# A change to a kernel

A Trainium2 kernel in raw Bass. Each change is traced through the code before it is run; then its result is given, and at the end why.

## The inputs

From the reference program:

~~~python
D_MODEL = 1024
BATCH = 1
SEQ = 1024
DEPTH = 2
DEC_BATCH = 8
DEC_SEQ = 8
PAST_LEN = 1024
PAGE_SIZE = 128
N_SB_LAYERS = (DEPTH + 1) // 2
N_RET_LAYERS = DEPTH // 2
H_A = 8
HD_A = 64
W_A = H_A * HD_A
SB_BIAS_INIT = -6.0
H_B = 4
DK_B = 128
DV_B = 128
F_B = H_B * DK_B
W_B = H_B * DV_B
H_C = 4
DK_C = 256
DV_C = 512
QK_C = H_C * DK_C
W_C = H_C * DV_C
W_EVEN_IN = 4 * W_A + 2 * F_B + 2 * W_B
W_EVEN_MIX = W_A + W_B
W_ODD_IN = 2 * QK_C + 2 * W_C
SPLITS_EVEN = (W_A, 2 * W_A, 3 * W_A, 4 * W_A, 4 * W_A + F_B, 4 * W_A + 2 * F_B, 4 * W_A + 2 * F_B + W_B)
SPLITS_ODD = (QK_C, 2 * QK_C, 2 * QK_C + W_C)
Q_BLOCK = 128
HGRN_CHUNK = 64
RET_CHUNK = 128
ROPE_BASE = 10000.0
NORM_EPS = 1e-6
kernel_name = 'stickbreak_hgrn2_retention_decoder_step'
_drawn_inputs = setup_inputs
def setup_inputs(seed: int = 0) -> dict:
    key = jax.random.key(seed)
    ks = jax.random.split(key, 17)
    f32 = jnp.float32
    n_pages = PAST_LEN // PAGE_SIZE
    n_used = DEC_BATCH * n_pages
    n_pool = (5 * n_used + 3) // 4
    nrm = jax.random.normal
    x_prompt = nrm(ks[0], (BATCH, SEQ, D_MODEL), f32)
    x_sample = nrm(ks[1], (DEC_BATCH, DEC_SEQ, D_MODEL), f32)
    cache_k = nrm(ks[2], (N_SB_LAYERS, n_pool, PAGE_SIZE, H_A, HD_A), f32)
    cache_v = nrm(ks[3], (N_SB_LAYERS, n_pool, PAGE_SIZE, H_A, HD_A), f32)
    page_table = jax.random.permutation(ks[4], n_pool)[:n_used].reshape(DEC_BATCH, n_pages).astype(jnp.int32)
    state_hgrn = 0.5 * nrm(ks[5], (N_SB_LAYERS, DEC_BATCH, H_B, DK_B, DV_B), f32)
    state_ret = 0.5 * nrm(ks[6], (N_RET_LAYERS, DEC_BATCH, H_C, DK_C, DV_C), f32)
    norm_g = 1.0 + 0.1 * nrm(ks[7], (DEPTH, D_MODEL), f32)
    w_in_even = nrm(ks[8], (N_SB_LAYERS, D_MODEL, W_EVEN_IN), f32) * D_MODEL ** -0.5
    w_out_even = nrm(ks[9], (N_SB_LAYERS, W_EVEN_MIX, D_MODEL), f32) * W_EVEN_MIX ** -0.5
    q_norm_g = 1.0 + 0.1 * nrm(ks[10], (N_SB_LAYERS, HD_A), f32)
    k_norm_g = 1.0 + 0.1 * nrm(ks[11], (N_SB_LAYERS, HD_A), f32)
    sb_logit_bias = SB_BIAS_INIT + 0.1 * nrm(ks[16], (N_SB_LAYERS, H_A), f32)
    hgrn_lower_bounds = 0.5 * nrm(ks[12], (N_SB_LAYERS + 1, F_B), f32)
    hgrn_out_norm_g = 1.0 + 0.1 * nrm(ks[13], (N_SB_LAYERS, DV_B), f32)
    w_in_odd = nrm(ks[14], (N_RET_LAYERS, D_MODEL, W_ODD_IN), f32) * D_MODEL ** -0.5
    w_out_odd = nrm(ks[15], (N_RET_LAYERS, W_C, D_MODEL), f32) * W_C ** -0.5
    return {'x_prompt': x_prompt, 'x_sample': x_sample, 'cache_k': cache_k, 'cache_v': cache_v,
            'page_table': page_table, 'state_hgrn': state_hgrn, 'state_ret': state_ret,
            'norm_g': norm_g, 'w_in_even': w_in_even, 'w_out_even': w_out_even,
            'q_norm_g': q_norm_g, 'k_norm_g': k_norm_g, 'sb_logit_bias': sb_logit_bias,
            'hgrn_lower_bounds': hgrn_lower_bounds,
            'hgrn_out_norm_g': hgrn_out_norm_g, 'w_in_odd': w_in_odd, 'w_out_odd': w_out_odd}
def setup_inputs(seed=0):
    import zlib
    import numpy as np
    out = dict(_drawn_inputs(seed))
    spreads = {}
    factors = {'q_norm_g': 64.0, 'sb_logit_bias': 64.0, 'cache_k': 8.0, 'cache_v': 8.0}
    for name, (base, spread) in spreads.items():
        noise = np.random.default_rng([zlib.crc32(name.encode()), seed]).standard_normal(out[name].shape)
        drawn = base * np.exp(spread * noise) if base else spread * noise
        out[name] = __import__('jax').numpy.asarray(drawn.astype(out[name].dtype))
    for name, factor in factors.items():
        out[name] = (out[name] * factor).astype(out[name].dtype)
    return out
~~~

## The kernel

This version passes the check below. Parts that the changes do not touch are left out, as marked.

~~~python
from contextlib import ExitStack, contextmanager
from dataclasses import dataclass
import numpy as np
import concourse.bass as bass
from concourse import mybir
F32 = mybir.dt.float32
F32R = mybir.dt.float32r
I32 = mybir.dt.int32
ACT = mybir.ActivationFunctionType
ALU = mybir.AluOpType
AX_X = mybir.AxisListType.X
P = 128
D = 1024
KD = D // P
TP = 1024
NS, LS = 8, 8
TS = NS * LS
T = TP + TS
NT = TP // P + 1
HA, DA = 8, 64
WA = HA * DA
HB, DB = 4, 128
WB = HB * DB
HC, DK, DV = 4, 256, 512
# ... lines 25 to 44 left out
def by_head(x):
    full = x.rearrange("f t -> (f t)")
    nr = x.shape[0] // (HC * P)
    prompt = full[0:x.shape[0] * TP].rearrange("(h p c r t) -> h p c r t", p=P, h=HC, r=nr, t=P)
# ... lines 49 to 60 left out
NX = 4
LEFT_FM = 16 * (3 * 4 + 8) // 2 + 16
_held = {}
@dataclass
class OutFirst:
    mix_fm: object
    weight: object
# ... lines 68 to 77 stand in the diff
        self.qk_in, self.v_in = [sem(f"qk_in{i}") for i in range(self.NQ)], [sem(f"v_in{i}") for i in range(self.NV)]
        self.smp_qk, self.smp_v, self.raw_in = sem("smp_qk"), sem("smp_v"), [sem(f"raw_in{r}") for r in range(DV // P)]
# ... lines 80 to 86 stand in the diff
    def in_retention(self):
        qk, v = DK // P * P, DV
        steps = lambda x: x.rearrange("p (n j t) -> p n j t", n=self.NQ, t=P)
        q, k = steps(self.at(0, 3 * qk)), steps(self.at(3 * qk, 3 * qk))
        v = self.at(6 * qk, 3 * DV).rearrange("p (n v) -> p n v", n=self.NV)
# ... lines 92 to 98 stand in the diff
        return q, k, v, decay, q_dec, ident, scm, v_s, s1, qd, qd_s
    def load(self, sp):
        q_fm, k_fm, v_tm, tables, weight = self.of
        q, k, v, decay, q_dec, ident, _, v_s, s1, _, _ = self.in_retention()
# ... lines 103 to 105 left out
        for n in range(3):
            for dst, src in ((q, q_fm), (k, k_fm)):
                sp.dma_start(dst[:, n], by_head(src)[0][0, :, n]).then_inc(self.qk_in[n], 16)
            sp.dma_start(v[:, n], v_tm[n * P:n * P + P, 0:DV]).then_inc(self.v_in[n], 16)
            if n == 0:
                for dst, src in zip(self.samples(s1), (q_fm, k_fm)):
                    sp.dma_start(dst, by_head(src)[1].rearrange("h p j t -> p h j t")).then_inc(self.smp_qk, 16)
                sp.dma_start(v_s, v_tm[TP:T].rearrange("t (h n) -> t h n", n=DV)).then_inc(self.smp_v, 16)
        sp.dma_start(flat(q_dec), tables[:, 5 * P:9 * P]).then_inc(self.q_dec_in, 16)
        for r in range(2):
            sp.dma_start(self.raw[:, r, :], weight[r * P:r * P + P, :]).then_inc(self.raw_in[r], 16)
    def samples(self, s1):
        return (s1[:, j, :].rearrange("p (h j t) -> p h j t", h=HC, t=TS) for j in range(2))
def project_in(nc, tag, *args):
    _held[tag] = args
def project_in_now(nc, tag, ahead, x_of, gain_dram, weight, segments, consts, qk_gain_dram=None):
    with nc.cleanup_on_exit(), ExitStack() as ctx:
# ... lines 123 to 129 stand in the diff
        h_lo = sb("h_lo", [P, KD, T], F32R)
        nx = NX if even else 2
        x_in = ahead.x_in if even else ahead.in_projection()[3]
# ... lines 133 to 136 left out
        gain = sb("gain", [P, KD])
# ... lines 138 to 144 left out
        if even:
            stage_fm, negative = ahead.stage_fm, _held["negative"]
# ... lines 147 to 154 left out
        else:
# ... lines 156 to 158 left out
            flat = lambda x: x.rearrange("p s c n -> p (s c n)").rearrange("p (c n) -> p c n", n=D)
            stage_tm = shared[:, 0:ntm].rearrange("p (s n) -> p s n", s=NSTAGE)
            rot = shared[:, ntm:ntm + nrot].rearrange("p (s n) -> p s n", s=4)
            mix = shared[:, 0:2 * KD * P].rearrange("p (s c n) -> p s c n", s=2, c=KD)
# ... lines 163 to 177 stand in the diff
        turned, hi_done, lo_done = sem("turned"), sem("hi"), sem("lo")
        raw_in = [sem("raw0"), sem("raw1")]
# ... lines 180 to 184 left out
        left_tm = [sem(f"left_tm{i}") for i in range(NSTAGE)] if even else ahead.left_tm
        left_fm = ahead.left_fm if even else [sem("left_fm0"), sem("left_fm1")]
# ... lines 187 to 190 left out
        NCONST = 16 * (4 if even else 2)
# ... lines 192 to 206 left out
        def split_by(c):
            return (odd_split if c % 2 else even_split), c // 2 + 1
        def o_bank(t, n):
            return bank[2 * (t % 3) + n]
# ... lines 211 to 219 left out
        def _(sp):
            def load_consts():
                sp.dma_start(ident[:], consts["ident"]).then_inc(const_in, 16)
                sp.dma_start(gain[:], gain_dram, allow_slow_non_contiguous=True).then_inc(const_in, 16)
            def load_raw(b, half):
                sp.dma_start(raw[:, half, :, :], w_rows[:, 4 * half:4 * half + 4, b * WBLK:(b + 1) * WBLK]).then_inc(raw_in[half], 16)
            if even:
                load_consts()
                for i in range(2):
                    sp.dma_start(qk_gain[:, i, :], qk_gain_dram[i].to_broadcast([P, DA])).then_inc(const_in, 16)
# ... lines 230 to 236 left out
                        sp.wait_ge(w_split, t - 2)
                        load_raw(1, t - 3)
# ... lines 239 to 257 stand in the diff
                sp.dma_start(sin, consts["sin"]).then_inc(table_in, 16)
                for half in range(2):
# ... lines 260 to 282 left out
        def _(pool):
            def split_slot(turn_of_slots, slot):
                for half in range(2):
# ... lines 286 to 292 left out
                    nc.gpsimd.tensor_tensor(lo, r, hi.bitcast(F32), ALU.subtract).then_inc(w_split, 1)
            def load_residual(t):
                if t >= 2:
                    pool.wait_ge(y_left[t % 2], 16 * (t // 2))
                    pool.wait_ge(turned, 2 * (t - 2) + 2)
                pool.dma_start(x_in[0:rows_of(t), t % 2, :], out.x_of(t)).then_inc(res_in[t % 2], 16)
# ... lines 299 to 306 stand in the diff
                    nc.gpsimd.tensor_copy(hi, r).then_inc(odd_hi, 1)
                    pool.wait_ge(odd_hi, c // 2 + 1)
                    nc.gpsimd.tensor_tensor(ow_lo[:, c, :], r, hi.bitcast(F32), ALU.subtract).then_inc(odd_split, 1)
                for t in range(2, NT):
                    load_residual(t)
                for slot in range(NSLOT):
                    if slot < NSLOT - 1:
                        pool.wait_ge(chunk_used, 2 * slot + 2)
                    else:
                        pool.wait_ge(o_full, NT)
# ... lines 317 to 323 left out
        def _(pe):
# ... lines 325 to 348 left out
            def unit(kind, at, it, sub, u):
# ... lines 350 to 355 left out
                if kind in BY_TOKEN:
                    t = tile_of(kind, u)
                    tok = slice(t * P, t * P + P)
# ... lines 359 to 365 left out
                else:
# ... lines 367 to 370 left out
                    cols = slice(f * P, f * P + P)
                    ops = [(w, h) for c in range(KD)
                           for h, w in parts((h_hi[:, c, g0:g0 + gn], h_lo[:, c, g0:g0 + gn]),
                                             (w_hi[:, 2 * pair + s, c, cols], w_lo[:, 2 * pair + s, c, cols]))]
# ... lines 375 to 381 stand in the diff
            early_units = UNITS[first] if first in BY_TOKEN else UNITS[first] // 2
            def chunk(t, c):
                hi, lo = m_hi[:, t % 2, c, :], m_lo[:, t % 2, c, :]
                ops = ((hi, ow_hi), (hi, ow_lo), (lo, ow_hi)) if t < NT - 1 else ((hi, ow_hi), (hi, ow_lo))
                for j, (m, w) in enumerate(ops):
                    for n in range(2):
                        mm = pe.matmul(o_bank(t, n)[:], m, w[:, c, n * 512:n * 512 + 512],
# ... lines 389 to 404 stand in the diff
                for t in range(2, NT - 2):
                    first_chunk(t)
                    for c in range(KD):
# ... lines 408 to 410 left out
                    mm.then_inc(o_full, 1)
                    if t == 2:
                        transpose_tile(1)
                for t in range(NT - 2, NT):
                    first_chunk(t)
                    for c in range(KD):
                        mm = chunk(t, c)
                        if t == NT - 1:
                            mm.then_inc(o_full if c == KD - 1 else chunk_used, 1)
# ... lines 420 to 458 left out
        def _(act):
# ... lines 460 to 469 left out
            def act_unit(kind, place, at, it, sub, u):
# ... lines 471 to 527 left out
                if kind == "rotary" and j == 5:
# ... lines 529 to 531 left out
                    prompt, sample = by_head(whole)
                    for part in range(2):
                        act.dma_start(prompt[head, :, :, part],
                                      stage_rot[:, s, part, 0:TP].rearrange("p (c t) -> p c t", t=P)).then_inc(left_fm[s], 16)
                    act.dma_start(sample[head], stage_rot[:, s, :, TP:T]).then_inc(left_fm[s], 16)
            def norm(t):
# ... lines 538 to 545 left out
                nc.scalar.activation(std[0:r, t:t + 1], ssum[0:r, t:t + 1], ACT.Sqrt,
                                     bias=eps[0:r, :], scale=1.0 / D).then_inc(std_done, 1)
            def cast(t):
                cast_hi(t, 0)
# ... lines 550 to 559 stand in the diff
            def store(t):
                act.wait_ge(added, t + 1)
                act.dma_start(out.y_of(t), x_in[0:rows_of(t), t % 2, :]).then_inc(y_left[t % 2], 16)
            act.wait_ge(eps_set, 1)
            if even:
                act.wait_ge(const_in, NCONST)
                for t in range(NT):
                    norm(t)
                    if t >= 1:
# ... lines 569 to 578 stand in the diff
                split_hi(3)
                for t in range(2):
# ... lines 581 to 611 left out
        def _(dve):
# ... lines 613 to 629 left out
            def dve_unit(kind, at, it, sub, u, norm_segments):
# ... lines 631 to 665 left out
                elif j % 2 == 1:
# ... lines 667 to 680 left out
                    dve.tensor_tensor(stage_rot[:, s, 0, g0:g0 + gn], rot[:, 0, 0:gn], rot[:, 2, 0:gn], ALU.subtract).then_inc(staged, 1)
                    dve.tensor_tensor(stage_rot[:, s, 1, g0:g0 + gn], rot[:, 3, 0:gn], rot[:, 1, 0:gn], ALU.add).then_inc(staged, 1)
            def scale(t):
# ... lines 684 to 689 left out
                dve.tensor_scalar(diag[0:r, t % 2, :], ident[0:r, :], rstd[0:r, t:t + 1], None, ALU.mult).then_inc(diag_done, 1)
            def split_lo(t):
# ... lines 692 to 699 stand in the diff
            def add(t):
                r = rows_of(t)
                dve.wait_ge(o_full, t + 1)
                dve.wait_ge(res_in[t % 2], 16 * (t // 2) + 16)
# ... lines 704 to 711 left out
            if even:
                dve.wait_ge(const_in, NCONST)
                for t in range(NT):
                    scale(t)
                    if t >= 1:
# ... lines 717 to 726 stand in the diff
                for t in range(2):
                    add(t)
                    scale(t)
                split_lo(3)
# ... lines 731 to 752 left out
class Pages:
    def __init__(self, nc, ctx, cache_k, cache_v, page_table):
        sb = lambda n, s, d=F32: ctx.enter_context(nc.sbuf_tensor(n, s, d))
        self.NU = 2 * NPAGE
        self.table = sb("page_table", [1, NS * NPAGE], I32)
        self.k = [sb(f"k_page{i}", [P, self.NU, WA]) for i in range(2)]
        self.v = [sb(f"v_page{i}", [P, self.NU, WA]) for i in range(2)]
        self.table_in = nc.alloc_semaphore("table_in")
        self.k_in = [[nc.alloc_semaphore(f"k_in{i}{g}") for g in range(NPAGE)] for i in range(2)]
        self.v_in = [nc.alloc_semaphore(f"v_in{i}") for i in range(2)]
        self.page_table = page_table
        self.cache_k, self.cache_v = (c.rearrange("g t h d -> g t (h d)") for c in (cache_k, cache_v))
# ... lines 765 to 775 left out
class FirstHead:
    NM = 7
# ... lines 778 to 784 stand in the diff
        self.v_prompt = self.place[:, 2 * TP:3 * TP].rearrange("p (c n) -> p c n", n=P)
        self.ident, self.tri, self.upper = (self.place[:, 3 * TP + i * P:3 * TP + (i + 1) * P] for i in range(3))
        self.biases = self.place[:, 3 * TP + 3 * P:3 * TP + 3 * P + HA]
        self.qk_samples = self.place[0:TS, 4 * TP:4 * TP + 2 * WA].rearrange("t (i n) -> t i n", i=2)
        self.mix_samples = self.place[:, 5 * T:5 * T + WA // P * TS].rearrange("p (c t) -> p c t", t=TS)
# ... lines 790 to 797 stand in the diff
        self.of = q_fm, sig_fm, neg_fm, bounds, masks
    def load_prompt(self, sp, q_tm, k_tm, v_tm, bias_dram, consts):
        tiles = lambda x: x[0:TP].rearrange("(t p) n -> p t n", p=P)[:, :, 0:P]
        for i, x in enumerate((q_tm, k_tm)):
            sp.dma_start(self.qk_prompt[:, i], tiles(x)).then_inc(self.qk_load, 16)
        for dst, src in ((self.ident, consts["ident"]), (self.tri, consts["tri"]), (self.upper, consts["mask"]),
                         (self.biases, bias_dram.to_broadcast([P, HA]))):
            sp.dma_start(dst, src).then_inc(self.table_in, 16)
# ... lines 806 to 812 stand in the diff
        for g in range(4):
            sp.dma_start(self.mask[32 * g:32 * g + 32, :, :], masks[0:32, 2:8, 0:32]).then_inc(self.mask_in, 16)
# ... lines 815 to 818 left out
        at, n = 0, T
# ... lines 820 to 823 left out
    def products(self, nc, pool, h, q, f, qd, e):
        nc.gpsimd.tensor_tensor(qd, q, f, ALU.mult).then_inc(self.qd_done, 1)
# ... lines 826 to 831 left out
def attend(nc, *args):
    _held["attend"] = args
def attend_now(nc, first, q_tm, k_prompt, v_prompt, k_samples, v_samples, gate_fm, bias_dram, cache_k, cache_v, page_table, mix_fm, consts):
    with nc.cleanup_on_exit(), ExitStack() as ctx:
        pages = Pages(nc, ctx, cache_k, cache_v, page_table)
        attend_prompt(nc, q_tm, k_prompt, v_prompt, k_samples, gate_fm, bias_dram, mix_fm, consts, pages, first)
        attend_samples(nc, q_tm, k_samples, v_samples, gate_fm, bias_dram, mix_fm, consts, pages, first)
def attend_prompt(nc, q_tm, k_tm, v_tm, k_samples, gate_fm, bias_dram, mix_fm, consts, pages, first):
    with nc.cleanup_on_exit(), ExitStack() as ctx:
        sb = lambda n, s, d=F32: ctx.enter_context(nc.sbuf_tensor(f"ap_{n}", s, d))
        sem = lambda n: nc.alloc_semaphore(f"ap_{n}")
        NQ = 512
        NZ, NX, ND, NW = 6, 6, 5, 3
# ... lines 845 to 847 left out
        later, at, spot = pages.v[1][:].rearrange("p u n -> p (u n)"), 0, []
# ... lines 849 to 851 left out
        v_odd, gate, w, sums = spot
        w, sums = (x.rearrange("p (x n) -> p x n", n=NQ) for x in (w, sums))
        ident, tri, mask, biases, qk_in = first.ident, first.tri, first.upper, first.biases, first.qk_prompt
# ... lines 855 to 867 left out
        const_in, gate_load = first.table_in, sem("gate_load")
# ... lines 869 to 875 left out
        mixed, mix_left = sem("mixed"), first.mix_left
# ... lines 877 to 1084 left out
def attend_samples(nc, q_tm, k_tm, v_tm, gate_fm, bias_dram, mix_fm, consts, pages, first):
    with nc.cleanup_on_exit(), ExitStack() as ctx:
        sb = lambda n, s, d=F32: ctx.enter_context(nc.sbuf_tensor(f"as_{n}", s, d))
        sem = lambda n: nc.alloc_semaphore(f"as_{n}")
        ps = lambda n, s: ctx.enter_context(nc.psum_tensor(f"as_{n}", s, F32))
        HP = HA // 2
# ... lines 1091 to 1098 left out
        mask, sel, own = sb("mask", [P, LS]), sb("sel", [P, 2 * LS]), sb("own", [P, WA])
# ... lines 1100 to 1104 left out
        gate, mix = sb("gate", [P, HP, TS]), first.mix_samples
# ... lines 1106 to 1114 left out
        first_in, const_in = sem("first_in"), sem("const_in")
# ... lines 1116 to 1124 left out
        outputs, mined, mix_left = sem("outputs"), sem("mined"), first.mix_left
        block = ctx.enter_context(nc.Block())
        NFIRST, NCONST = 16 * 3, 16 * 5
# ... lines 1128 to 1311 left out
        def _(dve):
# ... lines 1313 to 1363 left out
            for it in range(NTURN):
# ... lines 1365 to 1386 left out
                    pass
                finish(it, 0)
# ... lines 1389 to 1403 stand in the diff
        four = lambda n, s: [sb(f"{n}{h}", s) for h in range(HB)]
        sem = lambda n: nc.alloc_semaphore(f"hg_{n}")
        ps = lambda n, s: ctx.enter_context(nc.psum_tensor(f"hg_{n}", s, F32))
        NM, NCH, NG = first.NM, TP // P, 2
        NLEV, NPICK, NSAMPLE, APART = NM + 1, 6, 4, 4
# ... lines 1409 to 1415 left out
        gain, eps = sb("gain", [P, 1]), sb("eps", [P, 1])
        rest_of = lambda n, x: [x] + [sb(f"{n}{h}", [P, T]) for h in range(1, HB)]
        f, k, q, qd, e = (rest_of(n, x) for n, x in (("f", first.f), ("k", first.k), ("q", first.q), ("qd", first.qd), ("e", first.e)))
        v, gate, s0 = four("v", [P, NT, P]), four("gate", [P, T]), four("s0", [P, NS, P])
# ... lines 1420 to 1422 left out
        state = sb("state", [P, NCH + 1, P])
# ... lines 1424 to 1430 stand in the diff
        v_in, gate_in, s0_in = ([sem(f"{n}{h}") for h in range(HB)] for n in ("v_in", "g_in", "s_in"))
# ... lines 1432 to 1434 left out
        turned, held, updates, updates_s, state_done = sem("turned"), sem("held"), sem("updates"), sem("updates_s"), sem("state")
# ... lines 1436 to 1442 stand in the diff
        nth = {x: i for i, x in enumerate(order)}
        nth_pick = {x: i for i, x in enumerate(x for x in order if x[1] < NPICK)}
        nth_move = {(h, i - 1): n for n, (h, i) in enumerate(x for x in order if x[1] >= 1)}
# ... lines 1446 to 1472 left out
        def _(sp):
            rows = lambda h: slice(h * P, h * P + P)
            for h in range(HB):
                if h:
                    sp.dma_start(f[h][:], sig_fm[rows(h), :]).then_inc(sig_in[h], 16)
                    sp.dma_start(k[h][:], neg_fm[rows(h), :]).then_inc(neg_in[h], 16)
                    sp.dma_start(q[h][:], q_fm[rows(h), :]).then_inc(q_in[h], 16)
                if h == 1:
                    for dst, src in ((ident[:], consts["ident"]), (own[:], consts["own"]), (ones[:], consts["ones"])):
                        sp.dma_start(dst, src).then_inc(const_in, 16)
                    sp.dma_start(gain[:], out_gain.rearrange("(k a) -> k a", a=1), allow_slow_non_contiguous=True).then_inc(const_in, 16)
            for h in range(HB):
                sp.dma_start(v[h][:, 0:NT - 1, :], v_tm[0:TP, rows(h)].rearrange("(c p) n -> p c n", p=P)).then_inc(v_in[h], 16)
                sp.dma_start(v[h][0:TS, NT - 1, :], v_tm[TP:T, rows(h)]).then_inc(v_in[h], 16)
                sp.dma_start(s0[h][:], state_in[:, h].rearrange("b k v -> k b v")).then_inc(s0_in[h], 16)
                sp.dma_start(gate[h][:], gate_fm[rows(h), :]).then_inc(gate_in[h], 16)
            for h in range(HB):
                out = mix_fm[WA + h * P:WA + h * P + P, :]
                sp.wait_ge(state_done, NCH * (h + 1))
                sp.dma_start(state_prompt[h], state[:, NCH, :]).then_inc(state_left, 16)
# ... lines 1493 to 1503 stand in the diff
        def _(pool):
            def level(h, i):
                if i == 0 and h + 1 < HB:
# ... lines 1507 to 1512 left out
            def rest(h):
                pool.wait_ge(v_in[h], 32)
                if h == 0:
                    pool.wait_ge(const_in, NCONST)
# ... lines 1517 to 1529 left out
        def _(act):
# ... lines 1531 to 1545 left out
            def squares(h, g):
                src, _, tok = outputs_of(g)
# ... lines 1548 to 1551 left out
            def scales(h, g):
                _, total, tok = outputs_of(g)
# ... lines 1554 to 1592 left out
        def _(dve):
# ... lines 1594 to 1604 left out
            def pick(h, i):
                n = nth_pick[h, i]
                mask = first.mask[:, NPICK - 1 - i, :]
# ... lines 1608 to 1611 left out
                dve.copy_predicated(picks[h][:, 0:NCH, :], mask.unsqueeze(1).to_broadcast([P, NCH, 32]), near[n % 2][:, 0:NCH, :]).then_inc(picked, 1)
# ... lines 1613 to 1617 left out
            def finish(h, g):
                src, _, tok = outputs_of(g)
                n = tok.stop - tok.start
                dve.wait_ge(rs_done, 3 * h + g + 1)
# ... lines 1622 to 1628 stand in the diff
                for c in range(4 * g, 4 * g + 4):
                    u = o[g][:, c % 4, :]
                    if c == 0:
                        dve.tensor_copy(state[:, 1, :], u).then_inc(state_done, 1)
                    else:
                        dve.wait_ge(state_done, NCH * h + c)
                        dve.scalar_tensor_tensor(state[:, c + 1, :], state[:, c, :], ends[:, c:c + 1], u, ALU.mult, ALU.add).then_inc(state_done, 1)
            def states_s(h, g):
                dve.wait_ge(dec_done, h + 1)
                dve.wait_ge(updates_s, NG * h + g + 1)
# ... lines 1639 to 1667 left out
        def _(pe):
            def level(h, i):
# ... lines 1670 to 1678 left out
                if i < NPICK:
# ... lines 1680 to 1682 left out
                    for c in range(NCH + 1 if i < NSAMPLE else NCH):
                        for g in range(4 if c < NCH else 2):
                            tok = slice(c * P + 32 * g, c * P + 32 * g + 32)
# ... lines 1686 to 1701 left out
            def sums(h, g):
                _, total, tok = outputs_of(g)
                pe.wait_ge(sq_done, 3 * h + g + 1)
                pe.matmul(total, ones[:], sq[g % 2][:, 0:tok.stop - tok.start], start=True, stop=True).then_inc(sum_done, 1)
            def rest(h):
# ... lines 1707 to 1739 left out
                for c in range(NCH):
                    if c % 4 == 0:
                        pe.wait_ge(state_done, NCH * h + c + 4)
                    tok = slice(c * P, c * P + P)
# ... lines 1744 to 1762 left out
                mm.then_inc(o_done, 1)
                yield
                sums(h, NG)
            run(level, rest)
def project_out(nc, tag, mix_fm, weight, x_of, y_of):
    if tag == "out0":
# ... lines 1769 to 1776 stand in the diff
    _held["retention"] = args
def retention_out(nc, ahead, q_fm, k_fm, v_tm, g_tm, state_in, state_prompt, state_samples, mix_fm, consts, weight, x_of, y_of):
    with nc.cleanup_on_exit(), ExitStack() as ctx:
        sb = lambda n, s, d=F32: ctx.enter_context(nc.sbuf_tensor(f"rt_{n}", s, d))
        sem = lambda n: nc.alloc_semaphore(f"rt_{n}")
        ps = lambda n, s: ctx.enter_context(nc.psum_tensor(f"rt_{n}", s, F32))
        NCH, J, R = TP // P, DK // P, DV // P
# ... lines 1784 to 1786 left out
        NQ, NV = ahead.NQ, ahead.NV
# ... lines 1788 to 1797 left out
        q, k, v, decay, q_dec, ident, scm, v_s, s1_odd, qd, qd_s = ahead.in_retention()
# ... lines 1799 to 1812 left out
        m_hi, m_lo = sb("m_hi", [P, 2, R, P], F32R), sb("m_lo", [P, 2, R, P], F32R)
# ... lines 1814 to 1823 left out
        table_in, const_in, smp_qk, smp_v, stacked = ahead.table_in, sem("const_in"), ahead.smp_qk, ahead.smp_v, [sem(f"stacked{s}") for s in range(NS)]
# ... lines 1825 to 1835 left out
        o_done, u_done, us_done = sem("o"), sem("u"), sem("us")
        sq_done, ln_done, rs_done, gated, state_done, s1_done = (sem(n) for n in ("sq", "ln", "rs", "gated", "state", "s1"))
        tr_done, m_rounded, m_split = sem("tr"), sem("m_rounded"), sem("m_split")
# ... lines 1839 to 1841 left out
        state_left, y_left = sem("state_left"), sem("y_left")
# ... lines 1843 to 1964 left out
        def _(pool):
            def split_weights(h):
                for r in range(1, R, 2):
                    pool.wait_ge(w_rounded, R * h + r + 1)
                    nc.gpsimd.tensor_tensor(w_lo[:, r, :], raw_of(h, r), w_hi[:, r, :].bitcast(F32), ALU.subtract).then_inc(w_split_p, 1)
# ... lines 1970 to 2008 left out
        def _(pe):
# ... lines 2010 to 2023 left out
            def turn_out(m):
# ... lines 2025 to 2027 left out
                for r in range(R):
                    part = og[:, m % 2, r * P:r * P + P]
# ... lines 2030 to 2179 left out
            def round_weights(h):
                for r in range(R):
                    if h and r < R - 1:
                        act.wait_ge(w_used, (R - 1) * (h - 1) + r + 1)
                    elif h:
                        act.wait_ge(full, 2 * out_of[h - 1, NCH - 1] + 2)
                    act.wait_ge(raw_in[r], 16 * (h + 1))
                    nc.scalar.copy(w_hi[:, r, :], raw_of(h, r)).then_inc(w_rounded, 1)
# ... lines 2188 to 2251 left out
            def split_weights(h):
                for r in range(0, R, 2):
                    dve.wait_ge(w_rounded, R * h + r + 1)
                    dve.tensor_tensor(w_lo[:, r, :], raw_of(h, r), w_hi[:, r, :].bitcast(F32), ALU.subtract).then_inc(w_split_d, 1)
# ... lines 2256 to 2378 left out
def build(nc, a, o, consts):
    dram = lambda n, s: nc.dram_tensor(n, s, F32).ap()
    q_tm = dram("q_tm", (T, WA))
# ... lines 2382 to 2384 left out
    k_p, v_p, k_s, v_s = (tm2(o[n]) for n in ("k_prompt", "v_prompt", "k_sample", "v_sample"))
# ... lines 2386 to 2406 left out
    project_out(nc, "out0", mix0, a["w_out_even"][0], tile(x_p, x_s), tile(y1, y1[TP:T]))
    q1_fm, k1_fm = dram("q1_fm", (HC * DK, T)), dram("k1_fm", (HC * DK, T))
    v1_tm, g1_tm = dram("v1_tm", (T, WC)), dram("g1_tm", (T, WC))
    def head_fm(x, first=0):
# ... lines 2411 to 2422 left out
    consts = {n[6:]: nc.dram_tensor(n, v.shape, mybir.dt.from_np(v.dtype), kind="ExternalInput").ap()
              for n, v in arrays.items() if n.startswith("table_")}
# ... lines 2425 to 2438 left out
~~~

## The check

Each version is built for the chip and then run in the instruction-level simulator with its race detector on. The run must end, and the outputs must be finite and agree with the reference within bounds. A version can fail by a data race, a semaphore race, a deadlock, NaN or inf, wrong values, a read of memory that it has not written, or a refusal by the build. The simulator fills memory that was never written with NaN and refuses most reads of bytes that still belong to an earlier tile. The race detector takes semaphore waits and drains, with what follows from them, as order. Queue order serves between TensorE's matmuls and transposes, except in the row-tile case below; on another engine it does not order a compute instruction's write after an earlier compute instruction's read, whatever the distance. It also counts as data races, when nothing orders them, two engines on one PSUM bank and 32-partition quadrant, reads included; two matmuls from different row tiles of one tiling mode into one bank and quadrant; and two Pool instructions in which different Q7 cores both read or both write the same 16 partitions, the cores being counted from each operand's start partition. A wait on an engine's compute instruction covers its earlier compute instructions. Most reads of SBUF or PSUM bytes last written under another tensor's name are refused, padding included.

## Change 1, to the kernel above

~~~diff
--- before.py
+++ after.py
@@ -68,10 +68,19 @@
     x_of: object
     y_of: object
 class Ahead:
-    N, NQ, NV = 4 * T + 2 * T + 2 * D, 3, 3
-    def __init__(self, nc, ctx, q_fm, k_fm, v_tm, tables, weight):
+    NA, NB, NQ, NV = 4 * T + 2 * T, 2 * D, 3, 3
+    NRAW = KD // 2
+    def __init__(self, nc, ctx, part, q_fm, k_fm, v_tm, tables, weight, out):
         sem = lambda n: nc.alloc_semaphore(f"ahead_{n}")
-        self.place = ctx.enter_context(nc.sbuf_tensor("ahead_place", [P, self.N], F32))
+        self.part = part, ctx.enter_context(nc.sbuf_tensor("ahead_place", [P, self.NB], F32))
+        self.out = out
+        self.oraw = self.at(0, self.NRAW * D).rearrange("p (c n) -> p c n", n=D)
+        self.mix = self.at(4 * D, 2 * KD * P).rearrange("p (s c n) -> p s c n", s=2, c=KD)
+        self.mix_last, self.mix_samples = self.at(self.NA + D, TP), self.at(self.NA - TS, TS)
+        self.oraw_in, self.mix_in = [sem(f"oraw{i}") for i in range(self.NRAW)], [sem(f"mix{i}") for i in range(2)]
+        self.mix_left = sem("mix_left")
+        self.mix_cols = out.mix_fm.rearrange("(c p) t -> p c t", p=P)
+        self.out_rows = out.weight.rearrange("(c p) n -> p c n", p=P)
         self.k_dec = ctx.enter_context(nc.sbuf_tensor("ahead_k_dec", [P, HC], F32))
         self.raw = ctx.enter_context(nc.sbuf_tensor("ahead_raw", [P, 2, D], F32))
         self.table_in, self.q_dec_in = sem("table_in"), sem("q_dec_in")
@@ -80,7 +89,14 @@
         self.left_tm = [sem(f"left_tm{i}") for i in range(NSTAGE)]
         self.of = q_fm, k_fm, v_tm, tables, weight
     def at(self, first, n):
-        return self.place[:, first:first + n]
+        part, first = (self.part[1], first - self.NA) if first >= self.NA else (self.part[0], first)
+        return part[:, first:first + n]
+    def load_weights(self, sp):
+        for c in range(self.NRAW):
+            sp.dma_start(self.oraw[:, c, :], self.out_rows[:, c, :]).then_inc(self.oraw_in[c], 16)
+    def load_mixes(self, sp):
+        for t in range(2):
+            sp.dma_start(self.mix[:, t, 0:KD - 1, :], self.mix_cols[:, 0:KD - 1, t * P:t * P + P]).then_inc(self.mix_in[t], 16)
     def in_projection(self):
         stage_rot = self.at(0, 4 * T).rearrange("p (s a t) -> p s a t", s=2, a=2)
         return stage_rot, self.at(4 * T, T), self.at(5 * T, T), self.at(6 * T, 2 * D).rearrange("p (s n) -> p s n", s=2)
@@ -92,7 +108,7 @@
         per_head = lambda x: x.rearrange("p (h t) -> p h t", h=HC)
         decay, q_dec = per_head(self.at(3072, 512)), per_head(self.at(3584, 512))
         ident, scm = self.at(6400, P), self.at(4096, 2 * P).rearrange("p (i n) -> p i n", i=2)
-        v_s = self.place[0:TS, 4352:6400].rearrange("t (h v) -> t h v", h=HC)
+        v_s = self.at(4352, 2048)[0:TS].rearrange("t (h v) -> t h v", h=HC)
         s1 = self.at(7552, 2 * DV).rearrange("p (j v) -> p j v", v=DV)
         qd = self.at(6528, 512).rearrange("p (i j t) -> p i j t", i=2, t=P)
         qd_s = self.at(7040, 512).rearrange("p (h j t) -> p h j t", h=HC, t=TS)
@@ -123,7 +139,7 @@
         sb = lambda n, s, d=F32: ctx.enter_context(nc.sbuf_tensor(f"{tag}_{n}", s, d))
         sem = lambda n: nc.alloc_semaphore(f"{tag}_{n}")
         even = tag == "even"
-        out = None if even else OutFirst(*_held.pop("out0"))
+        out = None if even else ahead.out
         bank = [ctx.enter_context(nc.psum_tensor(f"{tag}_bank{i}", [P, 512], F32)) for i in range(NBANK)]
         turn = [ctx.enter_context(nc.psum_tensor(f"{tag}_turn{i}", [P, 4, P], F32)) for i in range(2)]
         h_hi = sb("h_hi", [P, KD, T + TS], F32R)
@@ -163,15 +179,15 @@
             m_hi, m_lo = sb("m_hi", [P, 2, KD, P], F32R), sb("m_lo", [P, 2, KD, P], F32R)
             square, lower = stage_rot[:, 0, 0, 0:D], x_in[0:TS, 0, 0:2 * WBLK]
             ow_hi, ow_lo = flat(w_hi[:]), flat(w_lo[:])
-            oraw = ahead.at(0, KD // 2 * D).rearrange("p (c n) -> p c n", n=D)
-            NRAW = KD // 2
-            oraw_in = [sem(f"oraw{i}") for i in range(NRAW)]
+            oraw, oraw_in, NRAW = ahead.oraw, ahead.oraw_in, ahead.NRAW
             mix_in, res_in, y_left = ([sem(f"{n}{i}") for i in range(2)] for n in ("mix", "res", "y_left"))
             even_hi, even_split, odd_hi, odd_split = sem("even_hi"), sem("even_split"), sem("odd_hi"), sem("odd_split")
             m_hi_done, m_split = sem("m_hi"), sem("m_split")
+            first_hi, first_split, parts_of_mix = sem("first_hi"), sem("first_split"), (slice(0, 4), slice(4, KD - 1), slice(KD - 1, KD))
             o_full, added, summed, chunk_used, table_in = sem("o_full"), sem("added"), sem("summed"), sem("chunk_used"), sem("table_in")
-            mix_cols = out.mix_fm.rearrange("(c p) t -> p c t", p=P)
-            ow_rows = out.weight.rearrange("(c p) n -> p c n", p=P)
+            mix_cols, ow_rows = ahead.mix_cols, ahead.out_rows
+            def first_mixes(cs):
+                return ahead.mix_last.rearrange("p (t n) -> p t n", n=P)[:, 0:2].unsqueeze(2) if cs.stop == KD else ahead.mix[:, :, cs, :]
         const_in = sem("const_in")
         x_load = [sem(f"x_load{i}") for i in range(nx)]
         sumsq_done, std_done, rstd_done, diag_done = sem("sumsq"), sem("std"), sem("rstd"), sem("diag")
@@ -239,19 +255,20 @@
             else:
                 def load_mix(t):
                     r = rows_of(t)
-                    if t >= 2:
-                        sp.wait_ge(m_split, t - 1)
+                    if t >= 4:
+                        sp.wait_ge(m_split, t - 3)
                     sp.dma_start(mix[:, t % 2, :, 0:r], mix_cols[:, :, t * P:t * P + r]).then_inc(mix_in[t % 2], 16)
-                for c in range(KD):
-                    if c >= NRAW:
-                        sp.wait_ge(*split_by(c - NRAW))
+                load_consts()
+                for c in range(NRAW, KD):
+                    sp.wait_ge(*split_by(c - NRAW))
                     sp.dma_start(oraw[:, c % NRAW, :], ow_rows[:, c, :]).then_inc(oraw_in[c % NRAW], 16)
-                    if c < 2:
-                        load_mix(c)
-                    if c == 2:
-                        load_consts()
+                    if c == NRAW + 1:
+                        sp.wait_ge(ahead.mix_left, 32 * HB)
+                        for t in range(2, 4):
+                            load_mix(t)
                 for t in range(2, NT):
-                    load_mix(t)
+                    if t >= 4:
+                        load_mix(t)
                     if t in (3, 4):
                         load_raw(0, t - 3)
                 sp.dma_start(cos, consts["cos"]).then_inc(table_in, 16)
@@ -299,8 +316,12 @@
             pool.sem_inc(w_used, 2)
             if not even:
                 for c in range(1, KD, 2):
-                    if c < 4:
-                        load_residual(c // 2)
+                    if c == 1:
+                        load_residual(0)
+                    if c == 5:
+                        pool.wait_ge(ahead.mix_left, 32 * HB)
+                        pool.wait_ge(first_split, 3)
+                        load_residual(1)
                     r, hi = oraw[:, c % NRAW, :], ow_hi[:, c, :]
                     pool.wait_ge(oraw_in[c % NRAW], 16 * (c // NRAW) + 16)
                     pool.sem_inc(w_at_hand, 1)
@@ -375,7 +396,6 @@
                 product(out, ops, u == 0)
             for by in (True, False):
                 pe.sem_inc(free[by], NBANK)
-            pe.wait_ge(const_in, NCONST)
             first, first_n, _, first_at = next(starts())
             assert first_n == 1
             early = 0
@@ -389,16 +409,26 @@
                                        start=(c == 0 and j == 0), stop=(c == KD - 1 and j == len(ops) - 1))
                 return mm
             def first_chunk(t):
-                pe.wait_ge(m_split, t + 1)
+                pe.wait_ge(m_split, t - 1)
                 if t >= 3:
                     pe.wait_ge(added, t - 2)
+            def begin_tiles():
+                for hi_part, w, done, first_of in ((m_hi, ow_hi, (even_hi, 1), True), (m_lo, ow_hi, (first_split, 1), False),
+                                                   (m_hi, ow_lo, (even_split, 1), False)):
+                    if first_of:
+                        pe.wait_ge(first_hi, 1)
+                    pe.wait_ge(*done)
+                    for t in range(2):
+                        for n in range(2):
+                            pe.matmul(o_bank(t, n)[:], hi_part[:, t, 0, :], w[:, 0, n * 512:n * 512 + 512], start=first_of, stop=False)
             def project_tiles():
-                for c in range(KD):
+                begin_tiles()
+                for c in range(1, KD):
+                    pe.wait_ge(*split_by(c))
+                    for i, cs in enumerate(parts_of_mix):
+                        if c == cs.start:
+                            pe.wait_ge(first_split, i + 1)
                     for t in range(2):
-                        if c == 0:
-                            first_chunk(t)
-                        if t == 0:
-                            pe.wait_ge(*split_by(c))
                         mm = chunk(t, c)
                         if c == KD - 1:
                             mm.then_inc(o_full, 1)
@@ -550,10 +580,14 @@
                 cast_hi(t, 1)
             def split_hi(t):
                 r = rows_of(t)
-                act.wait_ge(mix_in[t % 2], 16 * (t // 2) + 16)
-                if t >= 2:
-                    act.wait_ge(o_full, t - 1)
+                act.wait_ge(mix_in[t % 2], 16 * (t // 2))
+                act.wait_ge(o_full, t - 1)
                 nc.scalar.copy(m_hi[:, t % 2, :, 0:r], mix[:, t % 2, :, 0:r]).then_inc(m_hi_done, 1)
+            def split_first_hi(i):
+                if i == 0:
+                    for x in ahead.mix_in:
+                        act.wait_ge(x, 16)
+                nc.scalar.copy(m_hi[:, :, parts_of_mix[i], :], first_mixes(parts_of_mix[i])).then_inc(first_hi, 1)
             def round_weights(c):
                 act.wait_ge(oraw_in[c % NRAW], 16 * (c // NRAW) + 16)
                 nc.scalar.copy(ow_hi[:, c, :], oraw[:, c % NRAW, :]).then_inc(even_hi, 1)
@@ -569,10 +603,11 @@
                         cast(t - 1)
                 cast(NT - 1)
             else:
-                split_hi(0)
-                round_weights(0)
-                split_hi(1)
-                for c in range(2, KD, 2):
+                split_first_hi(0)
+                round_weights(2)
+                split_first_hi(1)
+                split_first_hi(2)
+                for c in range(4, KD, 2):
                     round_weights(c)
                 act.wait_ge(const_in, NCONST)
                 split_hi(2)
@@ -692,8 +727,12 @@
                 r = rows_of(t)
                 hi = m_hi[:, t % 2, :, 0:r]
                 lo = m_lo[:, t % 2, :, :] if r == P else m_hi[:, t % 2, :, r:2 * r]
-                dve.wait_ge(m_hi_done, t + 1)
+                dve.wait_ge(m_hi_done, t - 1)
                 dve.tensor_tensor(lo, mix[:, t % 2, :, 0:r], hi.bitcast(F32), ALU.subtract).then_inc(m_split, 1)
+            def split_first_lo(i):
+                cs = parts_of_mix[i]
+                dve.wait_ge(first_hi, i + 1)
+                dve.tensor_tensor(m_lo[:, :, cs, :], first_mixes(cs), m_hi[:, :, cs, :].bitcast(F32), ALU.subtract).then_inc(first_split, 1)
             def split_weights(c):
                 dve.wait_ge(even_hi, c // 2 + 1)
                 dve.tensor_tensor(ow_lo[:, c, :], oraw[:, c % NRAW, :], ow_hi[:, c, :].bitcast(F32), ALU.subtract).then_inc(even_split, 1)
@@ -717,10 +756,14 @@
                         gain_and_split(t - 1)
                 gain_and_split(NT - 1)
             else:
-                split_lo(0)
+                dve.wait_ge(oraw_in[0], 16)
+                dve.tensor_copy(ow_hi[:, 0, :], oraw[:, 0, :]).then_inc(even_hi, 1)
+                split_first_lo(0)
                 split_weights(0)
-                split_lo(1)
-                for c in range(2, KD, 2):
+                split_weights(2)
+                split_first_lo(1)
+                split_first_lo(2)
+                for c in range(4, KD, 2):
                     split_weights(c)
                 dve.wait_ge(const_in, NCONST)
                 split_lo(2)
@@ -778,7 +821,7 @@
     def __init__(self, nc, ctx, q_fm, sig_fm, neg_fm, bounds, masks):
         sb = lambda n, s, d=F32: ctx.enter_context(nc.sbuf_tensor(f"first_{n}", s, d))
         sem = lambda n: nc.alloc_semaphore(f"first_{n}")
-        self.place = sb("place", [P, NX * D + 2 * T])
+        self.place = sb("place", [P, Ahead.NA])
         self.x_in = self.place[:, 0:NX * D].rearrange("p (s n) -> p s n", s=NX)
         self.stage_fm = self.place[:, NX * D:NX * D + 2 * T].rearrange("p (s t) -> p s t", s=2)
         self.qk_prompt = self.place[:, 0:2 * TP].rearrange("p (a c n) -> p a c n", a=2, c=TP // P)
@@ -790,8 +833,10 @@
         self.left_fm, self.v_load = ([sem(f"{n}{i}") for i in range(2)] for n in ("left_fm", "v_load"))
         self.table_in, self.qk_load, self.samples_in, self.mix_left = (sem(n) for n in ("table_in", "qk_load", "samples_in", "mix_left"))
         self.f, self.k, self.q, self.qd, self.e = (self.place[:, i * T:(i + 1) * T] for i in range(5))
-        self.mask = sb("mask", [P, 6, 32], I32)
-        self.ab, self.diff, self.half = sb("ab", [P, 2, HB]), sb("diff", [P, 2, HB]), sb("half", [P, 2, HB])
+        at = NX * D + 2 * D
+        self.mask = self.place[:, at:at + 6 * 32].bitcast(I32).rearrange("p (l n) -> p l n", l=6)
+        self.ab, self.diff, self.half = (self.place[:, at + 6 * 32 + i * 2 * HB:at + 6 * 32 + (i + 1) * 2 * HB].rearrange("p (e h) -> p e h", e=2)
+                                         for i in range(3))
         self.lb, self.om = self.half[:, 0, :], self.half[:, 1, :]
         self.ab_in, self.f_in, self.k_in, self.q_in, self.mask_in = (sem(n) for n in ("ab_in", "f_in", "k_in", "q_in", "mask_in"))
         self.prep, self.f_done, self.k_done, self.qd_done, self.e_done = sem("prep"), sem("f"), sem("k"), sem("qd"), sem("e")
@@ -806,7 +851,7 @@
         sp.dma_start(self.v_prompt, tiles(v_tm)).then_inc(self.v_load[0], 16)
     def load(self, sp):
         q_fm, sig_fm, neg_fm, bounds, masks = self.of
-        sp.dma_start(self.ab[:], bounds.rearrange("e (h k) -> k e h", k=P), allow_slow_non_contiguous=True).then_inc(self.ab_in, 16)
+        sp.dma_start(self.ab, bounds.rearrange("e (h k) -> k e h", k=P), allow_slow_non_contiguous=True).then_inc(self.ab_in, 16)
         sp.dma_start(self.f, sig_fm[0:P, :]).then_inc(self.f_in, 16)
         sp.dma_start(self.k, neg_fm[0:P, :]).then_inc(self.k_in, 16)
         sp.dma_start(self.q, q_fm[0:P, :]).then_inc(self.q_in, 16)
@@ -1389,15 +1434,8 @@
                 copy_weights(it, 1)
                 finish(it, 1)
 def hgrn(nc, q_fm, sig_fm, v_tm, gate_fm, bounds, out_gain, state_in, state_prompt, state_samples, mix_fm, consts):
-    neg_fm = _held["negative"] = nc.dram_tensor("sig_neg_fm", (WB, T), F32).ap()
-    q_tm, k_tm, v_attend, _, _, _, bias_dram, *_ = _held["attend"]
-    _held["prompt"] = q_tm, k_tm, v_attend, bias_dram
-    with nc.cleanup_on_exit(), ExitStack() as ctx:
-        first = FirstHead(nc, ctx, q_fm, sig_fm, neg_fm, bounds, consts["level_mask"])
-        project_in_now(nc, "even", first, *_held.pop("even"))
-        attend_now(nc, first, *_held.pop("attend"))
-        hgrn_now(nc, first, q_fm, sig_fm, neg_fm, v_tm, gate_fm, out_gain, state_in, state_prompt, state_samples, mix_fm, consts)
-def hgrn_now(nc, first, q_fm, sig_fm, neg_fm, v_tm, gate_fm, out_gain, state_in, state_prompt, state_samples, mix_fm, consts):
+    _held["hgrn"] = q_fm, sig_fm, v_tm, gate_fm, bounds, out_gain, state_in, state_prompt, state_samples, mix_fm, consts
+def hgrn_now(nc, first, ahead, q_fm, sig_fm, neg_fm, v_tm, gate_fm, out_gain, state_in, state_prompt, state_samples, mix_fm, consts):
     with nc.cleanup_on_exit(), ExitStack() as ctx:
         sb = lambda n, s, d=F32: ctx.enter_context(nc.sbuf_tensor(f"hg_{n}", s, d))
         two = lambda n, s: [sb(f"{n}{i}", s) for i in range(2)]
@@ -1424,7 +1462,7 @@
         vx = sb("vx", [TS, NS, P])
         s1, s_dec = sb("s1", [P, NS, P]), sb("s_dec", [P, NS, P])
         sq, rs = two("sq", [P, 4 * P]), two("rs", [P, 4 * P])
-        on, mix = sb("on", [P, 4 * P]), sb("mix", [P, T])
+        on, mix, mix_s = sb("on", [P, 4 * P]), ahead.mix_last, ahead.mix_samples
         const_in, eps_set, cleared, zeroed = sem("const_in"), sem("eps_set"), sem("cleared"), sem("zeroed")
         sig_in, neg_in = ([None] + [sem(f"{n}{h}") for h in range(1, HB)] for n in ("sig_in", "neg_in"))
         q_in = [first.q_in] + [sem(f"q_in{h}") for h in range(1, HB)]
@@ -1436,7 +1474,7 @@
         vx_done, dec_done, s1_done, s_left = sem("vx"), sem("dec"), sem("s1"), sem("s_left")
         o_done, sq_done, sum_done, ln_done, rs_done, on_done, mixed = (
             sem("o"), sem("sq"), sem("sum"), sem("ln"), sem("rs"), sem("on"), sem("mixed"))
-        mix_left, state_left = sem("mix_left"), sem("state_left")
+        mix_left, state_left = ahead.mix_left, sem("state_left")
         block = ctx.enter_context(nc.Block())
         NCONST = 16 * 4
         order = [(h, s - APART * h) for s in range(APART * (HB - 1) + NLEV) for h in range(HB) if 0 <= s - APART * h < NLEV]
@@ -1493,11 +1531,17 @@
                 sp.wait_ge(s1_done, NG * (h + 1))
                 sp.dma_start(state_samples[:, h].rearrange("b k v -> k b v"), s1[:]).then_inc(s_left, 16)
                 sp.wait_ge(mixed, 3 * h + 2)
-                sp.dma_start(out[:, 0:TP], mix[:, 0:TP]).then_inc(mix_left, 16)
+                sp.dma_start(out[:, 0:TP], mix).then_inc(mix_left, 16)
                 sp.wait_ge(mixed, 3 * h + 3)
-                sp.dma_start(out[:, TP:T], mix[:, TP:T]).then_inc(mix_left, 16)
-            sp.wait_ge(mix_left, 32 * HB)
-            sp.wait_ge(first.mix_left, 16 * (HA // 2 + 1))
+                sp.dma_start(out[:, TP:T], mix_s).then_inc(mix_left, 16)
+                if h == 1:
+                    sp.wait_ge(o_done, 3)
+                    sp.wait_ge(dec_done, 1)
+                    ahead.load_weights(sp)
+                if h == HB - 2:
+                    sp.wait_ge(mix_left, 32 * (HB - 1))
+                    sp.wait_ge(first.mix_left, 16 * (HA // 2 + 1))
+                    ahead.load_mixes(sp)
             sp.wait_ge(state_left, 16 * HB)
             sp.wait_ge(s_left, 16 * HB)
         @block.gpsimd
@@ -1622,7 +1666,7 @@
                 dve.wait_ge(mixed, 3 * h + g)
                 dve.tensor_tensor(on[:, 0:n], src, rs[g % 2][:, 0:n], ALU.mult).then_inc(on_done, 1)
                 dve.wait_ge(on_done, 3 * h + g + 1)
-                dve.scalar_tensor_tensor(mix[:, tok], on[:, 0:n], gain[:, 0:1], gate[h][:, tok], ALU.mult, ALU.mult).then_inc(mixed, 1)
+                dve.scalar_tensor_tensor(mix[:, tok] if g < NG else mix_s, on[:, 0:n], gain[:, 0:1], gate[h][:, tok], ALU.mult, ALU.mult).then_inc(mixed, 1)
             def states(h, g):
                 ends = first.blocks(f[h], e[h], NM)
                 dve.wait_ge(updates, NG * h + g + 1)
@@ -1769,8 +1813,16 @@
         _held["out0"] = (mix_fm, weight, x_of, y_of)
         return
     q_fm, k_fm, v_tm, *_, consts = args = _held.pop("retention")
+    q_hg, sig_fm, v_hg, gate_hg, bounds, *rest_hg = _held.pop("hgrn")
+    neg_fm = _held["negative"] = nc.dram_tensor("sig_neg_fm", (WB, T), F32).ap()
+    q_tm, k_tm, v_attend, _, _, _, bias_dram, *_ = _held["attend"]
+    _held["prompt"] = q_tm, k_tm, v_attend, bias_dram
     with nc.cleanup_on_exit(), ExitStack() as ctx:
-        ahead = Ahead(nc, ctx, q_fm, k_fm, v_tm, consts["ret_p"], weight)
+        first = FirstHead(nc, ctx, q_hg, sig_fm, neg_fm, bounds, consts["level_mask"])
+        project_in_now(nc, "even", first, *_held.pop("even"))
+        attend_now(nc, first, *_held.pop("attend"))
+        ahead = Ahead(nc, ctx, first.place, q_fm, k_fm, v_tm, consts["ret_p"], weight, OutFirst(*_held.pop("out0")))
+        hgrn_now(nc, first, ahead, q_hg, sig_fm, neg_fm, v_hg, gate_hg, *rest_hg)
         project_in_now(nc, "odd", ahead, *_held.pop("odd"))
         retention_out(nc, ahead, *args, weight, x_of, y_of)
 def retention(nc, *args):
~~~

### Trace

**Step 1. The diff in order.**
- `Ahead`: one place of `N` becomes `part` (`first.place`, `NA` floats) plus `ahead_place` (`NB` floats). `oraw`, `mix`, `mix_last`, `mix_samples`, `oraw_in`, `mix_in`, `mix_left` are added. `at` picks a part; `load_weights` and `load_mixes` are new.
- `project_in_now`, odd: `oraw` and its semaphores come from `ahead`; `first_hi`, `first_split`, `parts_of_mix`, `first_mixes` are new.
- SP: it loads weights 4 to 7 and mixes from tile 2. Pool: residuals 0 and 1 move.
- PE: the `const_in` wait goes; `begin_tiles` does chunk 0 of tiles 0 and 1; `first_chunk` counts shift by two.
- ACT: `split_first_hi`, with `round_weights` starting at 2. DVE: it copies `ow_hi` chunk 0 and increments `even_hi`; `split_first_lo` is new.
- `FirstHead`: the place grows, and mask, ab, diff and half move into it.
- `hgrn` is held; `hgrn_now` uses `ahead.mix_last` and `mix_samples`, prefetches, and drops its last mix waits. `project_out` opens all the stages.

**Step 2. The address map.** T is 1088, so `NA` = 6528 and `NB` = 2048. Does any view straddle the parts? `v_s` is 4352..6400 and `ident` is 6400..6528, both in part 0. `qd` at 6528, `qd_s` at 7040 and `s1` at 7552..8576 map to 0..512, 512..1024 and 1024..2048 of part 1. `in_projection` ends its part-0 views at 6T = 6528, and its x_in starts there. No view straddles.

**Step 3. Views inside the hgrn stage.** Head 0 keeps f, k, q, qd, e at 0..5440. The mask is 6144..6336, and ab, diff and half reach 6360. `mix_samples` is 6464..6528. `oraw` is 0..4096 and `mix` is 4096..6144, so the prefetches miss mask, lb and om. The mask overlaps the even `stage_fm` (4096..6272); the wait before `first.load` is in left-out lines, so this stays open and carries no weight.

**Step 4. Is head 0 finished when `load_weights` is issued?** At h = 1, SP has passed `state_done` 16 and `s1_done` 4, then waits `o_done` 3 and `dec_done` 1. These cover head 0's states, sample states and outputs. `load_mixes` comes at h = 2, after `mix_left` 96 and `first.mix_left` 80. The 96 is exactly the six stores issued so far. Those stores fill DRAM rows 512..896, and attention fills 0..512, which are the seven chunks `0:KD - 1`. The attention's sample mix at 5440..5696 has left by then.

**Step 5. Chunk 7.** Head 3 writes rows 896..1024, which is chunk 7. `mix_last` still holds it, and `first_mixes` takes its first two tiles as [P, 2, 1, 128], matching `m_hi[:, :, 7:8, :]`. `mix_last` is part 1 columns 1024..2048, the same bytes as odd x_in slot 1. `load_residual(1)` waits `ahead.mix_left` 128 and `first_split` 3, so both the store and the reads are over. Slot 0 touches neither.

**Step 6. Arguments.** The held tuple has eleven items; five are named and six remain, and `hgrn_now` takes `out_gain` to `consts` as exactly six. `_held["attend"]` is read before it is popped. The order of names holds.

**Step 7. Mix counts from tile 2 on.** Local `mix_in[0]` is 16 for tile 2 and 32 for tile 4, and `split_hi` waits `16 * (t // 2)`. `load_mix(4)` waits `m_split` 1, which is tile 2; `load_mix(8)` waits 5, which is tile 6. `split_lo(2)` waits `m_hi_done` 1, and `first_chunk(2)` waits `m_split` 1. `split_hi(2)` waits `o_full` 1, the end of tile 0. These agree. The cos table over `ahead.mix` comes after SP's `m_split` 5, which covers the earlier DVE reads, and through `first_hi` the ACT reads.

**Step 8. Odd chunks on Pool.** Chunk 5 needs `first_split` 3, which DVE reaches after `split_weights(2)`. That needs `even_hi` 2 and nothing later from Pool, so no cycle appears.

**Step 9. Who increments `even_hi`?** Before, only ACT did, in `round_weights`. Now DVE does `dve.tensor_copy(ow_hi[:, 0, :], oraw[:, 0, :]).then_inc(even_hi, 1)`, while ACT does chunks 2, 4 and 6. The question is whether the two first increments are ordered.
- ACT: `split_first_hi(0)` waits for `ahead.mix_in` 16 twice, copies and increments `first_hi`. Then `round_weights(2)` waits `oraw_in[2]` 16, copies and increments `even_hi`.
- DVE: it waits `oraw_in[0]` 16, copies and increments `even_hi`.

All those loads were issued by hgrn's SP. ACT has no wait on anything DVE makes before `round_weights(2)`, and DVE's copy waits for nothing of ACT. The two increments are unordered.

**Step 10. Who waits for the first of them?** PE in `begin_tiles` takes `(even_hi, 1)` for `ow_hi` chunk 0 after `first_hi` 1. `first_hi` 1 precedes ACT's chunk 2 and says nothing about DVE. So ACT's increment alone can make the value 1, and PE may read chunk 0 before DVE has written it. DVE's own `split_weights(0)` waits `even_hi` 1 with the same double meaning, and the Vector page of the Trainium skill says that program order alone does not make a same-engine read-after-write safe. DVE's intervening `split_first_lo(0)` waits only for `first_hi`, so it does not cover DVE's own wait, and PE waits for its `first_split` 1 only after the first matmuls on `ow_hi` chunk 0.

**Step 11. Do later values repair it?** The wait for 2 in `split_weights(2)` needs both increments: ACT's next one is chunk 4, which needs `oraw_in[0]` 32. That load waits for `even_split` 1, which follows DVE's copy in DVE's queue. Only the wait for 1 is ambiguous. In usual timing DVE's copy is early and the values come out right, but the order is not enforced.

**Step 12. The other matmuls.** The first product of each `o_bank` has start set and the other two do not; chunks 4 and 7 wait `first_split` 2 and 3. The removed PE `const_in` wait guarded `ident`, which DVE waits for before building `diag`; any direct PE use lies in left-out lines.

**Step 13. Space.** hgrn gains about 12 KiB, and its total has left-out allocations, so it cannot be formed.

**Step 14. Weighing.** The two unordered increments of `even_hi`, either of which can satisfy the wait for 1 on PE and DVE, are present on every schedule and should be reported as a semaphore race. A data race on `ow_hi` chunk 0 is the same fault seen from the memory side and ranks second. Wrong values are unlikely with usual timing.

Verdict before the run: it fails with a semaphore race (chance of passing: 7 in 100).

### Result

The version failed with a semaphore race.

~~~text
SemaphoreRace: DVE (I-15988) waits for semaphore $148 odd_even_hi >= 1, which can be met by DVE (I-15984) (incremented it to 1) and also by Activation (I-15156) (incremented it to 2): on hardware the wait may pass after either.
~~~

## Trying a fix

Steps 9 and 10 found this: the message's DVE increment to 1 is the `tensor_copy` of chunk 0, the Activation one is `round_weights(2)`. A repair can order the second after the first; one ACT wait does so and keeps every count of `even_hi`.

~~~diff
--- before.py
+++ after.py
@@ -605,4 +605,5 @@
             else:
                 split_first_hi(0)
+                act.wait_ge(even_hi, 1)
                 round_weights(2)
                 split_first_hi(1)
~~~

ACT cannot increment `even_hi` until DVE's increment has made it 1, so a wait for 1 on DVE or PE always means chunk 0, and 2 means chunk 2 as well. DVE's copy needs only `oraw_in[0]` 16, so no cycle arises, and space is unchanged. The main risk is a second fault hidden by the first, in the moved buffers, the mask overlap or waits on left-out lines; the printed counts agree, so passing is likelier. Chance of passing: 77 in 100.

The patched version passed the check.

The pass confirms that ordering the two increments clears the report, and the check finds no second fault behind it; the patched version was not run on a chip. The patch cures the fault on DVE and PE alike. It also adds order that no data needs: ACT's chunk 2 copy, and the ACT work queued behind it, now wait for DVE's chunk 0 copy, which gives up that overlap. No other printed place needs mending.

## Why change 1 failed

The rule, from the message, is that a wait must not be satisfiable by different unordered increments. An increment that a wait did not count is safe when it is ordered after the wait or after the increments that the wait counted. In the earlier passing kernel ACT alone incremented `even_hi`, so its own queue gave each count one meaning.

The fault could show on a chip. If ACT's copy ends first, PE may read `ow_hi` chunk 0 unwritten, since the engines run in parallel and synchronise only through semaphores. Not run.

The trace in hindsight. The forecast of a semaphore race was right. Steps 9 and 10 decided it. The message confirms the DVE wait; it does not name the PE wait, which the patched version covers as well.

Step 1 is wrong on one point: `load_residual(0)` stays at chunk 1, and only `load_residual(1)` moves, from chunk 3 to chunk 5. Step 9 leaves out ACT's earlier wait for `eps_set`, which does not change its conclusion.

The data race on `ow_hi` chunk 0, ranked second, is the same fault, and the same order closes it. Steps 3, 12 and 13 left the mask's load over `stage_fm`, direct PE use of `ident` and hgrn's space open on left-out lines; the patched version keeps all three and passed.

To carry over. When one chunk's work moves to another engine but keeps incrementing the old semaphore, check every wait on it for a value that the old engine's increments alone could reach, unless other waits order the increments of the two engines. Check the moved engine's own wait as well as the consumer's.
